# A change to a kernel

A Trainium2 kernel in Tile. Each change is traced through the code before it is run; then its result is given, and at the end why.

## The inputs

From the reference program:

~~~python
D_MODEL = 1024
BATCH = 1
SEQ = 512
DEPTH = 1
RET_HEADS = 4
RET_DK = 128
RET_DV = 256
RET_CHUNK = 128
ROPE_BASE = 10000.0
ATT_PATTERNS = ((128, 1), (512, 4), (2048, 16))
ATT_GROUPS = 3
ATT_HEADS_PER_GROUP = 4
ATT_HEADS = ATT_GROUPS * ATT_HEADS_PER_GROUP
ATT_DH = 128
ATT_QBLOCK = 128
REL_BUCKETS = 32
REL_MAX_EXACT = REL_BUCKETS // 2
REL_MAX_DIST = 2048
N_EXPERTS = 32
TOP_K = 4
D_EXPERT = D_MODEL
SWIGLU_LIMIT = 7.0
SWIGLU_ALPHA = 1.702
MOE_BLOCK = 128
EPS = 1e-6
GN_EPS = 1e-5
RET_QK_W = RET_HEADS * RET_DK
RET_V_W = RET_HEADS * RET_DV
ATT_W = ATT_HEADS * ATT_DH
ATT_OUT_W = ATT_HEADS_PER_GROUP * ATT_DH
IN_SPLITS = (RET_QK_W, RET_QK_W, RET_V_W, RET_V_W, ATT_W, ATT_W, ATT_W, D_MODEL, D_MODEL)
IN_W = 9728
kernel_name = "hybrid_retention_dilated_moe_block"
_drawn_inputs = setup_inputs
def setup_inputs(seed: int = 0) -> dict:
    key = jax.random.key(seed)
    ks = jax.random.split(key, 20)
    D, L, E, F = D_MODEL, DEPTH, N_EXPERTS, D_EXPERT
    nrm = jax.random.normal
    f32 = jnp.float32
    return {
        "x": nrm(ks[0], (BATCH, SEQ, D), f32),
        "c": nrm(ks[1], (BATCH, D), f32),
        "w_ada": nrm(ks[2], (L, D, 6 * D), f32) * (0.5 * D ** -0.5),
        "b_ada": nrm(ks[3], (L, 6 * D), f32) * 0.02,
        "g_mix": 1.0 + 0.02 * nrm(ks[4], (L, D), f32),
        "w_in": nrm(ks[5], (L, D, IN_W), f32) * D ** -0.5,
        "rel_bias": nrm(ks[6], (REL_BUCKETS, ATT_HEADS), f32) * 0.2,
        "w_ret_o": nrm(ks[7], (L, RET_V_W, D), f32) * RET_V_W ** -0.5,
        "w_att_o": nrm(ks[8], (L, ATT_OUT_W, D), f32) * ATT_OUT_W ** -0.5,
        "w_o": nrm(ks[9], (L, D, D), f32) * D ** -0.5,
        "g_ffn": 1.0 + 0.02 * nrm(ks[10], (L, D), f32),
        "w_router": nrm(ks[11], (L, D, E), f32) * D ** -0.5,
        "b_router": nrm(ks[12], (L, E), f32) * 0.01,
        "w_mlp1": nrm(ks[13], (L, E, D, 2 * F), f32) * D ** -0.5,
        "b_mlp1": nrm(ks[14], (L, E, 2 * F), f32) * 0.01,
        "w_mlp2": nrm(ks[15], (L, E, F, D), f32) * F ** -0.5,
        "b_mlp2": nrm(ks[16], (L, E, D), f32) * 0.01,
        "g_final": 1.0 + 0.02 * nrm(ks[17], (D,), f32),
    }
def setup_inputs(seed=0):
    import zlib
    import numpy as np
    out = dict(_drawn_inputs(seed))
    spreads = {}
    factors = {'g_mix': 5.731,
     'rel_bias': 5.897,
     'g_ffn': 3.877,
     'b_router': 6.305,
     'b_mlp1': 8.0,
     'b_mlp2': 64.0,
     'g_final': 8.449}
    for name, (base, spread) in spreads.items():
        noise = np.random.default_rng([zlib.crc32(name.encode()), seed]).standard_normal(out[name].shape)
        drawn = base * np.exp(spread * noise) if base else spread * noise
        out[name] = __import__('jax').numpy.asarray(drawn.astype(out[name].dtype))
    for name, factor in factors.items():
        out[name] = (out[name] * factor).astype(out[name].dtype)
    return out
~~~

## The kernel

This version passes the check below. Parts that the changes do not touch are left out, as marked.

~~~python
import math
from contextlib import ExitStack
import numpy as np
import concourse.bass as bass
import concourse.tile as tile
import concourse.bacc as bacc
from concourse import mybir
from concourse.bass import ds
F32 = mybir.dt.float32
F32R = mybir.dt.float32r
BF = mybir.dt.bfloat16
I32 = mybir.dt.int32
U32 = mybir.dt.uint32
AF = mybir.ActivationFunctionType
OP = mybir.AluOpType
AX = mybir.AxisListType
PSUM = bass.MemoryType.PSUM
P = 128
D = 1024
S = 512
KC = 8
NT = 4
E = 32
CAP = 96
F2 = 2048
EPS = 1e-6
GN_EPS = 1e-5
SCALE = 128 ** -0.5
NEG = -1e30
RQ, RK, RV, RG, AQ, AK, AV, GA, GB = 0, 512, 1024, 2048, 3072, 4608, 6144, 7680, 8704
NRA = 3
NRB = 5
NRC = 4
LH = 6
LL = 4
POOL_SET = (3, 11, 19)
ROWS = S + P
def _bucket(dist):
    dist = np.asarray(dist, np.int32)
    ratio = np.log(np.maximum(dist, 1).astype(np.float32) / np.float32(16)) / np.float32(math.log(2048 / 16))
    large = 16 + (ratio * np.float32(16)).astype(np.int32)
    large = np.minimum(large, 31)
    return np.where(dist < 16, dist, large)
def _constants():
    c = {}
    pos = np.arange(S, dtype=np.float32)
    inv = (np.float32(10000.0) ** (-np.arange(64, dtype=np.float32) / np.float32(64))).astype(np.float32)
    ang = (pos[None, :] * inv[:, None]).astype(np.float32)
    cos, sin = np.cos(ang).astype(np.float32), np.sin(ang).astype(np.float32)
    c["k_rope"] = np.stack([np.concatenate([cos, cos]), np.concatenate([sin, -sin])], 1)
    j = np.arange(P)[:, None]
    x = np.arange(S)[None, :]
    dec = []
    for h in range(4):
# ... lines 55 to 58 left out
    def put(base, t, dist, valid):
        if valid:
            oh[int(_bucket(dist)), base + t] = 1.0
        else:
            oh[32, base + t] = 1.0
    for t in range(384):
        d = 255 - t
        put(0, t, max(d, 0), 0 <= d <= 128)
    for t in range(256):
        m = 127 - t
        put(384, t, 4 * max(m, 0), m >= 0)
        put(640, t, 4 * max(m, 0), m >= 0 and m % 4 == 0)
    c["k_bucket"] = oh
    c["k_flip"] = np.ascontiguousarray(np.eye(P, dtype=np.float32)[::-1])
    m = np.zeros((P, 420), np.float32)
    m[:, 0:128] = np.eye(P)
    m[:, 128:256] = (np.arange(P)[:, None] < np.arange(P)[None, :])
    m[:, 256:352] = np.arange(1, 97)[None, :]
    m[:, 352:384] = np.arange(32)[None, :]
    m[:, 384] = np.arange(P)
    m[:, 385] = S + np.arange(P)
    m[:, 386] = -(S + np.arange(P))
    m[:, 387] = np.arange(P) % 32
    m[:64, 388:420] = np.tile(np.eye(32), (2, 1))
    c["k_misc"] = m
    return c
def body(tc, a, out, dbg=None, stop=None):
    nc = tc.nc
    V, A, G, PE, SP = nc.vector, nc.scalar, nc.gpsimd, nc.tensor, nc.sync
    dbg = dbg or {}
    top = ExitStack()
    cp = top.enter_context(tc.tile_pool(name="const", bufs=1))
    wr = top.enter_context(tc.tile_pool(name="wr", bufs=NRA))
    hlx = ExitStack()
    hl = hlx.enter_context(tc.tile_pool(name="hl", bufs=6))
    def dram(ap, off, dims):
        return bass.AP(tensor=ap.tensor, offset=ap.offset + off, ap=dims)
    def bcast(ap, off, n, parts=P):
        return dram(ap, off, [[0, parts], [1, n]])
    misc = cp.tile([P, 420], F32, name="misc")
    SP.dma_start(misc, a["k_misc"])
    ident = misc[:, 0:128]
    ones_r = cp.tile([P, P], F32, name="ones_r")
    G.memset(ones_r, 1.0)
    mhalf = cp.tile([P, 1], F32, name="mhalf")
    G.memset(mhalf, -0.5)
    xn2 = nc.dram_tensor("s_h2", [ROWS, D], F32).ap()
    acc = nc.dram_tensor("s_acc", [ROWS, D], F32).ap()
    x1d = nc.dram_tensor("s_x1", [S, D], F32).ap()
    modr = nc.dram_tensor("s_mod", [1, 4096], F32).ap()
    btab = nc.dram_tensor("s_bias", [4, 896], F32).ap()
    stA = [nc.dram_tensor(f"s_sta{h}", [S, 2], F32).ap() for h in range(4)]
    stB = [nc.dram_tensor(f"s_stb{h}", [S, 2], F32).ap() for h in range(4)]
    wada, win = a["w_ada"], a["w_in"]
    def load_cols(src, ncols, col0, n, t, kc=KC, eng=SP):
        eng.dma_start(t, dram(src, col0, [[ncols, P], [P * ncols, kc], [1, n]]))
    rms_n = [0]
    def rms_cols(ss, n, eps, pool):
        r = pool.tile([P, 2], F32, name="rms")
        V.tensor_scalar(r[:, 0:1], ss, 1.0 / n, eps, op0=OP.mult, op1=OP.add)
        G.tensor_tensor(r[:, 1:2], r[:, 0:1], mhalf, op=OP.pow)
        return r[:, 1:2]
    p1 = ExitStack()
    psA = p1.enter_context(tc.tile_pool(name="psA", bufs=2, space=PSUM))
    attp = p1.enter_context(tc.tile_pool(name="attp", bufs=1, side="right", reuse_waits="tile"))
    ph = p1.enter_context(tc.tile_pool(name="hT", bufs=1, side="right", reuse_waits="tile"))
    hTh = ph.tile([P, KC, S], F32R, name="hTh")
    hTl = ph.tile([P, KC, S], F32R, name="hTl")
    cvec = cp.tile([P, KC], F32, name="cvec")
    SP.dma_start(cvec, a["c"].rearrange("o (k p) -> p (o k)", p=P))
    csig = cp.tile([P, KC], F32, name="csig")
    A.activation(csig, cvec, AF.Sigmoid)
    cs = cp.tile([P, KC], F32, name="cs")
    V.tensor_mul(cs, cvec, csig)
    def ada_acc(w, pool, n):
        ac = pool.tile([P, n], F32, name="ada_acc", bufs=2)
        V.tensor_scalar(ac, w[:, 0, :], cs[:, 0:1], None, op0=OP.mult)
        for kc in range(1, KC):
            V.scalar_tensor_tensor(ac, w[:, kc, :], cs[:, kc:kc + 1], ac, op0=OP.mult, op1=OP.add)
        return ac
    with ExitStack() as s0:
        p0 = s0.enter_context(tc.tile_pool(name="p0", bufs=1, side="right", reuse_waits="tile"))
        xin = p0.tile([P, NT, D], F32, name="xin")
        xv = a["x"].rearrange("o (t p) d -> p (o t) d", p=P)
        for t in range(NT):
            SP.dma_start(xin[:, t], xv[:, t])
        bcol = p0.tile([P, 16], F32, name="bcol")
        G.dma_start(bcol, dram(a["b_ada"], 0, [[1, P], [P, 16]]))
        gcol = p0.tile([P, KC], F32, name="gcol")
        G.dma_start(gcol, dram(a["g_mix"], 0, [[1, P], [P, KC]]))
        pm = psA.tile([P, 512], F32, name="pm", tag="pt")
        for i in range(4):
            w = p0.tile([P, KC, 256], F32, name="w_ada", bufs=5)
            load_cols(wada, 6144, 1024 + 256 * i, 256, w)
            for nb in range(2):
                for kc in range(KC):
                    PE.matmul(pm[:, 2 * i + nb:2 * i + nb + 1], w[:, kc, nb * P:(nb + 1) * P], cs[:, kc:kc + 1],
                              start=(kc == 0), stop=(kc == KC - 1))
            w = p0.tile([P, KC, 256], F32, name="w_ada", bufs=5)
            load_cols(wada, 6144, 256 * i, 256, w)
            ac = ada_acc(w, p0, 256)
            for nb in range(2):
                PE.matmul(pm[:, 16 + 2 * i + nb:17 + 2 * i + nb], ac[:, nb * P:(nb + 1) * P], ones_r[:, 0:1],
                          start=True, stop=True)
        scol = p0.tile([P, KC], F32, name="scol")
        V.scalar_tensor_tensor(scol, pm[:, 0:8], 1.0, bcol[:, 8:16], op0=OP.add, op1=OP.add)
        gm = p0.tile([P, KC], F32, name="gm")
        V.tensor_mul(gm, scol, gcol)
        sh = p0.tile([P, KC], F32, name="sh")
        V.tensor_add(sh, pm[:, 16:24], bcol[:, 0:8])
        ssq = p0.tile([P, NT], F32, name="ssq")
        xn = p0.tile([P, NT, D], F32, name="xn")
        for t in range(NT):
            A.activation(xn[:, t], xin[:, t], AF.Square, accum_out=ssq[:, t:t + 1])
            r = rms_cols(ssq[:, t:t + 1], D, EPS, p0)
            V.tensor_scalar(xn[:, t], xin[:, t], r, None, op0=OP.mult)
        for kc in range(KC):
            pt = psA.tile([P, S], F32, name="pt", tag="pt")
            for t in range(NT):
                PE.transpose(pt[:, t * P:(t + 1) * P], xn[:, t, kc * P:(kc + 1) * P], ident)
            hf = p0.tile([P, S], F32, name="hf", bufs=2)
            V.tensor_scalar(hf, pt, gm[:, kc:kc + 1], sh[:, kc:kc + 1], op0=OP.mult, op1=OP.add)
            A.activation(hTh[:, kc], hf, AF.Copy)
            V.tensor_sub(hTl[:, kc], hf, hTh[:, kc].bitcast(F32))
    def split(w, n=1024):
        hi = hl.tile([P, n], F32R, name="w_hi", tag="hi")
        lo = hl.tile([P, n], F32R, name="w_lo", tag="lo")
        return hi, lo
    queue = []
    ready = {}
    def want(key, src, ncols, col0, kc=KC):
        queue.append((key, src, ncols, col0, kc))
    def fetch(key):
        while key not in ready:
            two = queue[:2]
            del queue[:2]
            t = wr.tile([P, 2, KC, P], F32, name="w_raw", tag="wr")
            for i, (k, src, ncols, col0, kc) in enumerate(two):
                SP.dma_start(t[:, i, :kc], dram(src, col0, [[ncols, P], [P * ncols, kc], [1, P]]))
                ready[k] = t[:, i, :kc]
        return ready.pop(key)
    def unit(key, mh, ml, kc=KC):
        raw = fetch(key)
        hi = hl.tile([P, KC, P], F32R, name="w_hi", tag="hi")
        lo = hl.tile([P, KC, P], F32R, name="w_lo", tag="lo")
        A.activation(hi[:, :kc], raw, AF.Copy)
        V.tensor_sub(lo[:, :kc], raw, hi[:, :kc].bitcast(F32))
        ps = psA.tile([P, S], F32, name="pp", tag="pp")
        for k in range(kc):
            PE.matmul(ps, hi[:, k], mh[:, k], start=(k == 0), stop=False)
            PE.matmul(ps, hi[:, k], ml[:, k], start=False, stop=False)
            PE.matmul(ps, lo[:, k], mh[:, k], start=False, stop=(k == kc - 1))
        return ps
# ... lines 212 to 227 left out
    atH = attp.tile([P, 4, S], F32R, name="atH")
    atL = attp.tile([P, 4, S], F32R, name="atL")
    s1 = ExitStack()
    p1c = s1.enter_context(tc.tile_pool(name="p1c", bufs=1, side="right", reuse_waits="tile"))
    p1w = s1.enter_context(tc.tile_pool(name="p1w", bufs=2, side="right", reuse_waits="tile"))
    bias = p1c.tile([P, 4, 512], F32, name="bias")
    with ExitStack() as sb:
        pb = sb.enter_context(tc.tile_pool(name="pb", bufs=1, side="right", reuse_waits="tile"))
        rel = pb.tile([33, 12], F32, name="rel")
        G.memset(rel, NEG)
        G.dma_start(rel[0:32], a["rel_bias"])
        bk = pb.tile([33, 896], F32, name="bk")
        G.dma_start(bk, a["k_bucket"])
        bv = pb.tile([4, 896], F32, name="bv")
        for g, (c0, n) in enumerate(((0, 384), (384, 256), (640, 256))):
            pv = psA.tile([P, S], F32, name="pv", tag="pt")
            PE.matmul(pv[:4, :n], rel[:, 4 * g:4 * g + 4], bk[:, c0:c0 + n], start=True, stop=True)
            V.tensor_copy(bv[:, c0:c0 + n], pv[:4, :n])
        G.dma_start(btab, bv)
        bf = pb.tile([P, 4, 512], F32, name="bf")
        for c0, n, o in ((0, 256, 0), (384, 128, 256), (640, 128, 384)):
            G.dma_start(bf[:, :, o:o + n], dram(btab, c0, [[1, P], [896, 4], [1, n]]))
        flip = pb.tile([P, P], F32, name="flip")
        G.dma_start(flip, a["k_flip"])
        for h in range(4):
            pv = psA.tile([P, S], F32, name="pv", tag="pt")
            PE.matmul(pv, flip, bf[:, h], start=True, stop=True)
            V.tensor_copy(bias[:, h], pv)
    def p_order(ap):
        return ap.rearrange("p (a t) -> p t a", t=4)
    for h in range(4):
        qT, kT, vv = [], [], []
        for g in range(3):
            ps = unit((AQ, g, h), hTh, hTl)
            q = p1w.tile([P, S], F32, name=f"q{g}")
# ... lines 263 to 267 left out
        for g in range(3):
            ps = unit((AK, g, h), hTh, hTl)
            k = p1w.tile([P, S], F32, name=f"k{g}")
# ... lines 271 to 275 left out
        s = p1w.tile([P, 8, 256], F32, name="s", bufs=1)
        G.memset(s[:, 0, 0:P], NEG)
        for n in range(NT):
            if n % 2 == 0:
                ps = psA.tile([P, 2, 256], F32, name="sc", tag="ps")
# ... lines 281 to 286 left out
        for T in range(NT):
            if T % 2 == 0:
                ps = psA.tile([P, 2, 256], F32, name="sc", tag="ps")
# ... lines 290 to 293 left out
        st = p1w.tile([P, 8, 2], F32, name="st")
        V.tensor_reduce(st[:, :, 0], s, axis=AX.X, op=OP.max, negate=True)
        for i in range(8):
            A.activation(s[:, i], s[:, i], AF.Exp, bias=st[:, i, 0:1], accum_out=st[:, i, 1:2])
        G.dma_start(dram(stA[h], 0, [[2, P], [256, 4], [1, 2]]), st[:, 0:4])
        G.dma_start(dram(stB[h], 0, [[8, P], [2, 4], [1, 2]]), st[:, 4:8])
        so = p1w.tile([P, 8, 2], F32, name="so")
        G.dma_start(so[:, 0:4], dram(stB[h], 0, [[2, P], [256, 4], [1, 2]]))
        G.dma_start(so[:, 4:8], dram(stA[h], 0, [[8, P], [2, 4], [1, 2]]))
        mn = p1w.tile([P, 8], F32, name="mn")
        V.tensor_tensor(mn, st[:, :, 0], so[:, :, 0], op=OP.min)
        ex = p1w.tile([P, 2, 8], F32, name="ex")
# ... lines 306 to 308 left out
        lw = p1w.tile([P, 2, 8], F32, name="lw")
# ... lines 310 to 313 left out
        f = p1w.tile([P, 8], F32, name="f")
        V.tensor_mul(f, ex[:, 0], lw[:, 1])
        for g in range(3):
            ps = unit((AV, g, h), hTh, hTl)
            vT = p1w.tile([P, S], F32, name="vT")
            if g:
                A.activation(vT.rearrange("p (t a) -> p t a", t=4), p_order(ps), AF.Copy)
            else:
                A.activation(vT, ps, AF.Copy)
            pt = psA.tile([P, NT, P], F32, name="pt", tag="pt")
            for t in range(NT):
                PE.transpose(pt[:, t], vT[:, t * P:(t + 1) * P], ident)
            v = p1w.tile([P, NT, P], F32, name=f"v{g}")
            A.activation(v, pt, AF.Copy)
            vv.append(v)
        for i in range(8):
            V.tensor_scalar(s[:, i], s[:, i], f[:, i:i + 1], None, op0=OP.mult)
        blocks = []
        for n in range(NT):
# ... lines 333 to 338 left out
        po = psA.tile([P, S], F32, name="po", tag="po")
        pview = p_order(po)
        for b0 in range(0, len(blocks), 4):
            grp = blocks[b0:b0 + 4]
            pt = psA.tile([P, NT, P], F32, name="pt", tag="pt")
            for i, (si, b, _, _, _) in enumerate(grp):
                PE.transpose(pt[:, i], s[:, si, b * P:(b + 1) * P], ident)
            pT = p1w.tile([P, NT, P], F32, name="pT")
            if (b0 // 4) % 2:
                A.activation(pT[:, :len(grp)], pt[:, :len(grp)], AF.Copy)
            else:
                V.tensor_copy(pT[:, :len(grp)], pt[:, :len(grp)])
            for i, (_, _, v, kind, t) in enumerate(grp):
                o = po[:, t * P:(t + 1) * P] if kind == "n" else pview[:, t]
                k = b0 + i
                PE.matmul(o, v, pT[:, i], start=(k == 0), stop=(k == len(blocks) - 1), skip_group_check=True)
        A.activation(atH[:, h], po, AF.Copy)
        V.tensor_sub(atL[:, h], po, atH[:, h].bitcast(F32))
    s1.close()
# ... lines 358 to 360 left out
    rp = p1.enter_context(tc.tile_pool(name="rp", bufs=1, side="right", reuse_waits="tile"))
    rtH = rp.tile([P, KC, S], F32R, name="rtH")
    rtL = rp.tile([P, KC, S], F32R, name="rtL")
    s2 = ExitStack()
    p2c = s2.enter_context(tc.tile_pool(name="p2c", bufs=1, side="right", reuse_waits="tile"))
    p2w = s2.enter_context(tc.tile_pool(name="p2w", bufs=2, side="right", reuse_waits="tile"))
    rope = p2c.tile([P, 2, S], F32, name="rope")
    G.dma_start(rope, a["k_rope"])
    dec = p2c.tile([P, 4, S], F32, name="dec")
    G.dma_start(dec, a["k_decay"])
    z = wr.tile([P, D], F32, name="z", tag="wr")
# ... lines 372 to 375 left out
    def gates(h, yn):
        for c in range(2):
            ps = unit((RG, h, c), hTh, hTl)
            sg = p2w.tile([P, S], F32, name="sg")
            A.activation(sg, ps, AF.Sigmoid)
            V.tensor_mul(sg, sg, ps)
            pt = psA.tile([P, NT, P], F32, name="pt", tag="pt")
            for t in range(NT):
                PE.transpose(pt[:, t], yn[:, t, c * P:(c + 1) * P], ident)
            V.tensor_mul(sg, sg, pt.rearrange("p a b -> p (a b)"))
            A.activation(rtH[:, 2 * h + c], sg, AF.Copy)
            V.tensor_sub(rtL[:, 2 * h + c], sg, rtH[:, 2 * h + c].bitcast(F32))
    prev = None
    for h in range(4):
        rot = []
        for base in (RQ, RK):
            ps = unit((base, h), hTh, hTl)
            r = p2w.tile([P, S], F32, name=f"r{base}")
            tmp = p2w.tile([P, S], F32, name="rtmp")
# ... lines 395 to 400 left out
        v = p2w.tile([P, NT, 256], F32, name="rv")
        for c in range(2):
            ps = unit((RV, h, c), hTh, hTl)
            vT = p2w.tile([P, S], F32, name="rvT", bufs=1)
            A.activation(vT, ps, AF.Copy)
            pt = psA.tile([P, NT, P], F32, name="pt", tag="pt")
            for t in range(NT):
                PE.transpose(pt[:, t], vT[:, t * P:(t + 1) * P], ident)
            A.activation(v[:, :, c * P:(c + 1) * P], pt, AF.Copy)
        sT = []
        for j in range(NT):
            n = S - j * P
            ps = psA.tile([P, S], F32, name="rs", tag="ps")
            PE.matmul(ps[:, :n], rk[:, j * P:(j + 1) * P], rq[:, j * P:], start=True, stop=True)
            t = p2w.tile([P, n], F32, name=f"sT{j}", bufs=1)
            V.tensor_mul(t, ps[:, :n], dec[:, h, :n])
            sT.append(t)
        yn = p2w.tile([P, NT, 256], F32, name="yn")
        for i in range(NT):
            if i % 2 == 0:
                po = psA.tile([P, 2, 256], F32, name="y", tag="po")
# ... lines 422 to 424 left out
            bs = p2w.tile([P, 6], F32, name="bs")
            V.bn_stats(bs, y)
            mv = p2w.tile([P, 4], F32, name="mv")
            V.bn_aggr(mv[:, 0:2], bs)
            V.tensor_scalar(mv[:, 2:3], mv[:, 1:2], 1.0, GN_EPS, op0=OP.mult, op1=OP.add)
            G.tensor_tensor(mv[:, 3:4], mv[:, 2:3], mhalf, op=OP.pow)
            V.tensor_scalar(yn[:, i], y, mv[:, 0:1], mv[:, 3:4], op0=OP.subtract, op1=OP.mult)
        gates(h, yn)
    s2.close()
# ... lines 434 to 437 left out
    mp = mpx.enter_context(tc.tile_pool(name="mp", bufs=1))
    mw = s3.enter_context(tc.tile_pool(name="mw", bufs=2, side="right", reuse_waits="tile"))
    mgH = mp.tile([P, KC, S], F32R, name="mgH")
    mgL = mp.tile([P, KC, S], F32R, name="mgL")
    for m in range(KC):
        ps = unit((GB, m), hTh, hTl)
        sb_ = mw.tile([P, S], F32, name="sgb", bufs=1)
        A.activation(sb_, ps, AF.Sigmoid)
        ps = unit((GA, m), hTh, hTl)
        sa_ = mw.tile([P, S], F32, name="sga")
        A.activation(sa_, ps, AF.Sigmoid)
        ps = unit(("wb", m), atH, atL, 4)
        V.tensor_mul(sb_, sb_, ps)
        ps = unit(("wa", m), rtH, rtL)
        V.tensor_mul(sa_, sa_, ps)
        V.tensor_add(sa_, sa_, sb_)
        A.activation(mgH[:, m], sa_, AF.Copy)
        V.tensor_sub(mgL[:, m], sa_, mgH[:, m].bitcast(F32))
        for half in range(2):
            i = 2 * m + half
            w = wr.tile([P, KC, 256], F32, name="w_ada", tag="wr")
            load_cols(wada, 6144, 2048 + 256 * i, 256, w)
            ac = ada_acc(w, mw, 256)
            br = mw.tile([1, 256], F32, name="brow")
            G.dma_start(br, dram(a["b_ada"], 2048 + 256 * i, [[1, 1], [1, 256]]))
            V.tensor_add(ac[0:1], ac[0:1], br)
            pb_ = psA.tile([P, S], F32, name="pb", tag="pt")
            PE.matmul(pb_[0:1, :256], ones_r[:, 0:1], ac, start=True, stop=True)
            r, cc = divmod(i, 4)
            if r == 2:
                gf = mw.tile([1, 256], F32, name="gf")
                G.dma_start(gf, dram(a["g_ffn"], cc * 256, [[1, 1], [1, 256]]))
                V.scalar_tensor_tensor(br, pb_[0:1, :256], 1.0, gf, op0=OP.add, op1=OP.mult)
            else:
                V.tensor_copy(br, pb_[0:1, :256])
            G.dma_start(dram(modr, 256 * i, [[1, 1], [1, 256]]), br)
    if "mg" in dbg:
        SP.dma_start(dbg["mg"].rearrange("(h p) t -> p h t", p=P), mgH.bitcast(F32))
        SP.dma_start(dbg["rows"], bcast(modr, 0, 4096))
    s3.close()
    p1.close()
    mx = ExitStack()
    wb = mx.enter_context(tc.tile_pool(name="wrB", bufs=NRB, side="right", reuse_waits="tile"))
    rt = mx.enter_context(tc.tile_pool(name="rt", bufs=1, side="right", reuse_waits="tile"))
    rk1 = rt.tile([P, NT, E], F32, name="rk1")
    aux = rt.tile([P, NT, E, 6], BF, name="aux")
    selb = rt.tile([P, NT, E], BF, name="selb")
    trib = rt.tile([P, 2, P], BF, name="trib")
    V.tensor_copy(trib[:, 0], misc[:, 128:256])
    V.memset(trib[:, 1], 1.0)
    V.tensor_copy(aux[:, :, :, 0], misc[:, 384:385].to_broadcast([P, NT * E]).rearrange("p (t e) -> p t e", t=NT))
    for t in range(NT):
        G.memset(aux[:, t, :, 1], float(P * t))
    G.memset(aux[:, :, :, 2], 1.0)
    s4 = ExitStack()
    psB = s4.enter_context(tc.tile_pool(name="psB", bufs=2, space=PSUM, reuse_waits="tile"))
    q1 = s4.enter_context(tc.tile_pool(name="q1", bufs=1, side="right", reuse_waits="tile"))
    q2 = s4.enter_context(tc.tile_pool(name="q2", bufs=2, side="right", reuse_waits="tile"))
    hl2 = mpx.enter_context(tc.tile_pool(name="hl2", bufs=2, reuse_waits="tile"))
    wo = []
    for kc in range(KC):
        if kc % 2 == 0:
            w = wr.tile([P, 2, D], F32, name="w_o", tag="wr")
            SP.dma_start(w, dram(a["w_o"], kc * P * D, [[D, P], [P * D, 2], [1, D]]))
        pl = hl if kc < 6 else hl2
        hi = pl.tile([P, D], F32R, name="wo_hi", tag="hi")
        lo = pl.tile([P, D], F32R, name="wo_lo", tag="lo")
        A.activation(hi, w[:, kc % 2], AF.Copy)
        V.tensor_sub(lo, w[:, kc % 2], hi.bitcast(F32))
        wo.append((hi, lo))
    rows3 = q1.tile([P, 3, D], F32, name="rows3")
    for i in range(3):
        G.dma_start(rows3[:, i], bcast(modr, i * D, D))
    gtA, shF, gF = (rows3[:, i] for i in range(3))
    mcol = q1.tile([P, 2, KC], F32, name="mcol")
    G.dma_start(mcol, dram(modr, D, [[1, P], [D, 2], [P, KC]]))
    wrt = q1.tile([P, KC, E], F32, name="wrt")
    G.dma_start(wrt, a["w_router"].rearrange("o (k p) e -> p (o k) e", p=P))
    brt = q1.tile([P, E], F32, name="brt")
    G.dma_start(brt, bcast(a["b_router"], 0, E))
    pl = psB.tile([P, E], F32, name="pl", tag="ms")
    for kc in range(KC):
        PE.matmul(pl, mcol[:, 0, kc:kc + 1].to_broadcast([P, P]), wrt[:, kc], start=(kc == 0), stop=(kc == KC - 1))
    V.tensor_add(brt, pl, brt)
    wrg = q1.tile([P, KC, E], F32, name="wrg")
    V.tensor_tensor(wrg, wrt, mcol[:, 1, :, None].to_broadcast([P, KC, E]), op=OP.mult)
    iota32 = misc[:, 352:384]
    def residual(t):
        rows_t = slice(t * P, (t + 1) * P)
        xt = q2.tile([P, D], F32, name="xt")
        SP.dma_start(xt, a["x"][0, rows_t])
        x1 = q2.tile([P, D], F32, name="x1")
        x1T = q2.tile([P, KC, P], F32, name="x1T", bufs=1)
        ss = q2.tile([P, 4], F32, name="ss")
        pl = psB.tile([P, E], F32, name="pl", tag="ms")
        for n in range(2):
            c = slice(n * 512, (n + 1) * 512)
            o = psB.tile([P, 512], F32, name="o", tag="o", bufs=4)
            for kc in range(KC):
# ... lines 537 to 540 left out
            V.tensor_mul(x1[:, c], o, gtA[:, c])
            V.tensor_add(x1[:, c], x1[:, c], xt[:, c])
            pt = psB.tile([P, NT, P], F32, name="pt", tag="pt")
            for i in range(4):
                PE.transpose(pt[:, i], x1[:, n * 512 + i * P:n * 512 + (i + 1) * P], ident)
            A.activation(x1T[:, 4 * n:4 * n + 4], pt, AF.Copy)
            A.activation(xt[:, c], x1[:, c], AF.Square, accum_out=ss[:, n:n + 1])
            for kc in range(4 * n, 4 * n + 4):
                PE.matmul(pl, x1T[:, kc], wrg[:, kc], start=(kc == 0), stop=(kc == KC - 1))
        V.tensor_add(ss[:, 2:3], ss[:, 0:1], ss[:, 1:2])
        r = rms_cols(ss[:, 2:3], D, EPS, q2)
        lg = q2.tile([P, E], F32, name="lg", bufs=1)
        V.scalar_tensor_tensor(lg, pl, r, brt, op0=OP.mult, op1=OP.add)
        if "lg" in dbg:
            SP.dma_start(dbg["lg"][rows_t], lg)
        m8 = q2.tile([P, 8], F32, name="m8")
        V.max(m8, lg)
        i8 = q2.tile([P, 8], U32, name="i8")
        V.max_index(i8, m8, lg)
        i4 = q2.tile([P, 4], F32, name="i4")
        V.tensor_copy(i4, i8[:, :4])
        oh = q2.tile([P, 4, E], F32, name="oh4", bufs=1)
        V.tensor_tensor(oh, iota32[:, None, :].to_broadcast([P, 4, E]), i4[:, :, None].to_broadcast([P, 4, E]),
                        op=OP.is_equal)
        sel = q2.tile([P, E], F32, name="sel", bufs=1)
        V.tensor_reduce(sel, oh.rearrange("p k e -> p e k"), axis=AX.X, op=OP.add)
        V.tensor_copy(selb[:, t], sel)
        pr = psB.tile([P, E], F32, name="pr", tag="ms")
        for tt in range(t + 1):
            PE.matmul(pr, trib[:, 0 if tt == t else 1], selb[:, tt], start=(tt == 0), stop=(tt == t))
        V.scalar_tensor_tensor(rk1[:, t], pr, 1.0, sel, op0=OP.add, op1=OP.mult)
        nm = q2.tile([P, 2], F32, name="nm")
        V.tensor_scalar(nm[:, 0:1], m8[:, 0:1], -1.0, None, op0=OP.mult)
        e4 = q2.tile([P, 4], F32, name="e4")
        A.activation(e4, m8[:, :4], AF.Exp, bias=nm[:, 0:1], accum_out=nm[:, 1:2])
        V.reciprocal(nm[:, 0:1], nm[:, 1:2])
        V.tensor_tensor(oh, oh, e4[:, :, None].to_broadcast([P, 4, E]), op=OP.mult)
        gt = q2.tile([P, 2, E], F32, name="gt", bufs=1)
        V.tensor_reduce(gt[:, 1], oh.rearrange("p k e -> p e k"), axis=AX.X, op=OP.add)
        V.tensor_scalar(gt[:, 0], gt[:, 1], nm[:, 0:1], None, op0=OP.mult)
        V.tensor_copy(aux[:, t, :, 3], gt[:, 0])
        V.tensor_sub(gt[:, 1], gt[:, 0], aux[:, t, :, 3])
        V.tensor_copy(aux[:, t, :, 4], gt[:, 1])
        V.tensor_sub(aux[:, t, :, 5], gt[:, 1], aux[:, t, :, 4])
        SP.dma_start(x1d[rows_t], x1)
        V.scalar_tensor_tensor(xt, x1, r, gF, op0=OP.mult, op1=OP.mult)
        V.tensor_add(xt, xt, shF)
        SP.dma_start(xn2[rows_t], xt)
# ... lines 589 to 594 left out
    psC = s5.enter_context(tc.tile_pool(name="psC", bufs=2, space=PSUM, reuse_waits="tile"))
    hm = s5.enter_context(tc.tile_pool(name="hm", bufs=1, reuse_waits="tile"))
    wc = s5.enter_context(tc.tile_pool(name="wrC", bufs=NRC, side="right", reuse_waits="tile"))
    m1 = s5.enter_context(tc.tile_pool(name="m1", bufs=1, side="right", reuse_waits="tile"))
    m2 = s5.enter_context(tc.tile_pool(name="m2", bufs=2, side="right", reuse_waits="tile"))
    sel64 = m1.tile([64, E], F32R, name="sel64")
    V.tensor_copy(sel64, misc[:64, 388:420])
    bs = []
    for nm_, n in (("b_mlp1", F2), ("b_mlp2", D)):
        raw = wr.tile([64, n], F32, name="b_raw", tag="wr")
        for hh in range(2):
            G.dma_start(raw[32 * hh:32 * hh + 32], a[nm_][0])
        if n == F2:
            V.tensor_scalar(raw[:, 1::2], raw[:, 1::2], 1.0, None, op0=OP.add)
        b_ = m1.tile([64, n], F32R, name="b_hl" + nm_)
        V.tensor_copy(b_, raw)
# ... lines 611 to 616 left out
    def raw_tile():
        pl, tag = pools[ring[0] % len(pools)]
        ring[0] += 1
        return pl.tile([P, 2048], F32, name="w_moe", tag=tag)
    def high(src):
        hi = hm.tile([P, 1024], F32R, name="w_hi", bufs=LH + 2)
        A.activation(hi, src, AF.Copy)
        return hi
    def low(src, hi, pool):
        lo = hm.tile([P, 1024], F32R, name="w_lo", bufs=LL + 2)
        (G if pool else V).tensor_tensor(lo, src, hi.bitcast(F32), op=OP.subtract)
        return lo
    iota96 = misc[:, 256:352]
    def slot_hot(rk_e):
        oh = m2.tile([P, NT, CAP], BF, name="oh", bufs=1)
        V.tensor_tensor(oh, iota96[:, None, :].to_broadcast([P, NT, CAP]), rk_e[:, :, None].to_broadcast([P, NT, CAP]),
                        op=OP.is_equal)
        return oh
    def slot_sum(oh, aux_e):
        ps = psC.tile([CAP, 8], F32, name="psl", tag="sl", bufs=1)
        for t in range(NT):
            PE.matmul(ps[:, :6], oh[:, t], aux_e[:, t], start=(t == 0), stop=(t == NT - 1))
        return ps
    def slot_rows(ps):
        sl = m2.tile([CAP, 10], F32, name="sl")
        A.activation(sl[:, :6], ps[:, :6], AF.Copy)
        G.tensor_scalar(sl[:, 6:7], sl[:, 2:3], misc[:CAP, 386:387], misc[:CAP, 385:386], op0=OP.mult, op1=OP.add)
        G.tensor_add(sl[:, 7:8], sl[:, 0:1], sl[:, 1:2])
        idx = m2.tile([CAP, 1], I32, name="idx", bufs=4)
        G.tensor_add(sl[:, 9:10], sl[:, 6:7], sl[:, 7:8])
        G.tensor_copy(idx, sl[:, 9:10])
        xg = m2.tile([CAP, D], F32, name="xg")
        G.indirect_dma_start(out=xg, out_offset=None, in_=xn2,
                             in_offset=bass.IndirectOffsetOnAxis(ap=idx[:, :1], axis=0))
        G.tensor_add(sl[:, 8:9], sl[:, 3:4], sl[:, 4:5])
        gate = m2.tile([CAP, 1], F32, name="gate", bufs=4)
        G.tensor_add(gate, sl[:, 8:9], sl[:, 5:6])
        return idx, gate, xg
    def slots(rk_e, aux_e):
        return slot_rows(slot_sum(slot_hot(rk_e), aux_e))
    def turn_pe(xg, q):
        pt = psC.tile([P, 4, CAP], F32, name="pt", tag="pt", bufs=3)
        for i in range(4):
            c = 4 * q + i
            PE.transpose(pt[:, i], xg[:, c * P:(c + 1) * P], ident[:CAP, :CAP])
        return pt
    def turn_copy(pt, q, xh, xl):
        A.activation(xh[:, 4 * q:4 * q + 4], pt, AF.Copy)
        V.tensor_sub(xl[:, 4 * q:4 * q + 4], pt, xh[:, 4 * q:4 * q + 4].bitcast(F32))
    def x_tiles():
        xh = m2.tile([P, KC, CAP], F32R, name="xh")
        xl = m2.tile([P, KC, CAP], F32R, name="xl")
        return xh, xl
    def swiglu_a(u):
        gl = m2.tile([CAP, 256], F32, name="gl")
        V.tensor_scalar(gl, u[:, ::2], 7.0, None, op0=OP.min)
        ln = m2.tile([CAP, 256], F32, name="ln")
        V.tensor_scalar(ln, u[:, 1::2], 8.0, -6.0, op0=OP.min, op1=OP.max)
        sg = m2.tile([CAP, 256], F32, name="sg")
        A.activation(sg, gl, AF.Sigmoid, scale=1.702)
        return gl, ln, sg
    def swiglu_b(gl, ln, sg):
        G.tensor_mul(gl, gl, sg)
        av = m2.tile([CAP, 256], F32, name="av")
        G.tensor_mul(av, ln, gl)
        return av
    def finish(y, gate, idx):
        ys = m2.tile([CAP, D], F32, name="ys", bufs=1)
        for n in range(2):
            A.activation(ys[:, n * 512:(n + 1) * 512], y[n], AF.Copy, scale=gate)
        G.indirect_dma_start(out=acc, out_offset=bass.IndirectOffsetOnAxis(ap=idx[:, :1], axis=0), in_=ys,
                             in_offset=None, compute_op=OP.add)
    def overflow_list():
        pc = psC.tile([E, E], F32, name="pc", tag="pt", bufs=3)
        for t in range(NT):
            PE.matmul(pc, trib[:, 1, :E], selb[:, t], start=(t == 0), stop=(t == NT - 1))
        cn = m1.tile([E, 4, E], F32, name="cn")
        V.tensor_scalar(cn[:, 0], pc, float(CAP), None, op0=OP.is_gt)
        for b in range(2, 6):
            V.scalar_tensor_tensor(cn[:, 0], pc, float(b * CAP), cn[:, 0], op0=OP.is_gt, op1=OP.add)
        V.memset(cn[:, 2], 1.0)
        V.tensor_tensor_scan(cn[:, 1], cn[:, 2], cn[:, 0], 0.0, op0=OP.mult, op1=OP.add)
        V.tensor_scalar(cn[:, 2], cn[:, 1], misc[:E, 384:385], None, op0=OP.is_le)
        V.tensor_mul(cn[:, 3], cn[:, 2], cn[:, 1])
        le = m1.tile([E, 8], F32, name="le")
        V.tensor_reduce(le[:, 0:1], cn[:, 2], axis=AX.X, op=OP.add)
        V.tensor_reduce(le[:, 3:4], cn[:, 3], axis=AX.X, op=OP.max)
        V.tensor_sub(le[:, 4:5], misc[:E, 384:385], le[:, 3:4])
        V.tensor_scalar(le[:, 1:2], le[:, 4:5], 1.0, float(CAP), op0=OP.add, op1=OP.mult)
        V.tensor_copy(le[:, 2:3], cn[:, 1, E - 1:E])
        ld = nc.dram_tensor("s_list", [E, 3], F32).ap()
        G.dma_start(ld, le[:, 0:3])
        lb = m1.tile([P, E, 3], F32, name="lb")
        G.dma_start(lb.rearrange("p a b -> p (a b)"), bcast(ld, 0, 3 * E))
        li = m1.tile([1, E, 3], I32, name="li")
        V.tensor_copy(li, lb[0:1])
# ... lines 713 to 724 left out
    def load(i):
        kind, st, q = tiles[i]
        e, j = divmod(st, 4)
        w = raw_tile()
        if kind == "A":
            src = dram(w1, e * D * F2 + q * 2 * P * F2 + j * 512, [[F2, P], [P * F2, 4], [1, 512]])
            SP.dma_start(w.rearrange("p (k n) -> p k n", k=4), src)
        else:
            src = dram(w2, e * D * D + j * 2 * P * D, [[D, P], [P * D, 2], [1, D]])
            SP.dma_start(w.rearrange("p (k n) -> p k n", k=2), src)
        loaded[i] = w
    def part(i):
        return loaded[i // 2][:, (i % 2) * 1024:(i % 2) * 1024 + 1024]
    def prep_hi(i):
        if i < len(order):
            his[i] = high(part(i))
            if i % 24 in POOL_SET:
                los[i] = low(part(i), his[i], True)
    def prep_lo(i):
        if i >= len(order):
            return
        if i % 24 not in POOL_SET:
            los[i] = low(part(i), his[i], False)
        if i % 2:
            del loaded[i // 2]
            if i // 2 + len(pools) < len(tiles):
                load(i // 2 + len(pools))
# ... lines 752 to 754 left out
    X = {}
    SL = {0: slots(rk1[:, :, 0], aux[:, :, 0])}
# ... lines 757 to 760 left out
    with tc.manual_schedule():
# ... lines 762 to 765 left out
        for i, (kind, st, q) in enumerate(order):
            e, j = divmod(st, 4)
            hi, lo = his.pop(i), los.pop(i)
            if kind == "A":
                if q == 0:
                    S_ = state[st] = {}
                    S_["u"] = psC.tile([CAP, 512], F32, name="u", tag="u")
                    PE.matmul(S_["u"], sel64[:, e:e + 1].to_broadcast([64, CAP]), b1s[:, j * 512:(j + 1) * 512],
                              start=True, stop=False)
                    if j == 0:
                        state["y", e] = [psC.tile([CAP, 512], F32, name="y", tag="y") for _ in range(2)]
# ... lines 777 to 784 left out
                if q == 1 and st:
                    B_ = state[st - 1]
                    B_["pt"] = psC.tile([P, 2, CAP], F32, name="pt", tag="pt", bufs=3)
# ... lines 788 to 798 left out
            else:
                y = state["y", e]
                B_ = state[st]
# ... lines 802 to 810 left out
            if kind == "A":
                if q == 2 and st:
                    B_ = state[st - 1]
                    B_["ah"] = m2.tile([P, 2, CAP], F32R, name="ah")
                    B_["al"] = m2.tile([P, 2, CAP], F32R, name="al")
# ... lines 816 to 825 left out
            else:
                if st + 1 < nstep:
                    N_ = state[st + 1]
# ... lines 829 to 834 left out
                if st == nstep - 2 and q == 1:
                    B_ = state[st + 1]
                    B_["pt"] = psC.tile([P, 2, CAP], F32, name="pt", tag="pt", bufs=3)
                    for k in range(2):
                        PE.transpose(B_["pt"][:, k], B_["av"][:, k * P:(k + 1) * P], ident[:CAP, :CAP])
                    B_["ah"] = m2.tile([P, 2, CAP], F32R, name="ah")
                    B_["al"] = m2.tile([P, 2, CAP], F32R, name="al")
# ... lines 842 to 844 left out
    with tc.For_i(0, extra) as it:
        ev = nc.values_load(li[0:1, ds(it, 1), 0:1], min_val=0, max_val=E - 1)
        bo = m1.tile([P, 1], F32, name="bo")
        V.tensor_copy(bo, lb[:, ds(it, 1), 1:2])
        rke = m1.tile([P, NT], F32, name="rke")
        V.tensor_scalar(rke, rk1[:, :, ds(ev, 1)].rearrange("p t o -> p (t o)"), bo, None, op0=OP.subtract)
        axe = m1.tile([P, NT, 6], BF, name="axe")
        V.tensor_copy(axe, aux[:, :, ds(ev, 1), :].rearrange("p t o c -> p t (o c)"))
        idx, gate, xg = slots(rke, axe)
        bb1 = wr.tile([1, F2], F32, name="bb1", tag="wr")
        SP.dma_start(bb1, a["b_mlp1"][0, ds(ev, 1)])
        V.tensor_scalar(bb1[:, 1::2], bb1[:, 1::2], 1.0, None, op0=OP.add)
        bb2 = wr.tile([1, D], F32, name="bb2", tag="wr")
        SP.dma_start(bb2, a["b_mlp2"][0, ds(ev, 1)])
        xT = wr.tile([P, KC, CAP], F32, name="xT", tag="wr")
        for q in range(2):
            pt = psC.tile([P, 4, CAP], F32, name="pt", tag="pt", bufs=3)
# ... lines 862 to 865 left out
        y = [psC.tile([CAP, 512], F32, name="y", tag="y") for _ in range(2)]
        for j in range(4):
            u = psC.tile([CAP, 512], F32, name="u", tag="u")
            PE.matmul(u, ones_r[0:1, :CAP], bb1[:, j * 512:(j + 1) * 512], start=True, stop=False)
            for hf in range(2):
                w = wb.tile([P, 4, 512], F32, name="w_x1", tag="wb")
# ... lines 872 to 876 left out
            pt = psC.tile([P, 2, CAP], F32, name="pt", tag="pt", bufs=3)
            for i in range(2):
                PE.transpose(pt[:, i], av[:, i * P:(i + 1) * P], ident[:CAP, :CAP])
            aT = m2.tile([P, 2, CAP], F32, name="aT", bufs=1)
            V.tensor_copy(aT, pt)
            w = wb.tile([P, 2, D], F32, name="w_x2", tag="wb")
# ... lines 883 to 890 left out
    gl2 = wr.tile([P, 2, D], F32, name="gl2", tag="wr")
    G.dma_start(gl2[:, 0], bcast(modr, 3 * D, D))
    G.dma_start(gl2[:, 1], bcast(a["g_final"], 0, D))
    for t in range(NT):
        at = wb.tile([P, 2, D], F32, name="at", tag="wb")
# ... lines 896 to 899 left out
        ss = m2.tile([P, 1], F32, name="ss")
# ... lines 901 to 907 left out
_INS = ["x", "c", "w_ada", "b_ada", "g_mix", "w_in", "rel_bias", "w_ret_o", "w_att_o", "w_o", "g_ffn", "w_router",
        "b_router", "w_mlp1", "b_mlp1", "w_mlp2", "b_mlp2", "g_final"]
def kernel(**inputs):
# ... lines 911 to 915 left out
    for k, v in arrays.items():
        aps[k[3:] if k.startswith("in_") else k] = nc.dram_tensor(
            k, v.shape, mybir.dt.from_np(v.dtype), kind="ExternalInput").ap()
    out = nc.dram_tensor("out_0_dram", (1, S, D), F32, kind="ExternalOutput").ap()
# ... lines 920 to 924 left out
~~~

## The check

Each version is built for the chip and then run in the instruction-level simulator with its race detector on. The run must end, and the outputs must be finite and agree with the reference within bounds. A version can fail by a data race, a semaphore race, a deadlock, NaN or inf, wrong values, a read of memory that it has not written, or a refusal by the build. The simulator fills memory that was never written with NaN and refuses most reads of bytes that still belong to an earlier tile. Tile gives a tile its slot at its first write; tiles of one tag take their slots in the order in which the code first writes them, while other ready work may be reordered; a deadlock over slots is found when the kernel is built.

## Change 1, to the kernel above

~~~diff
--- before.py
+++ after.py
@@ -102,6 +102,9 @@
     G.memset(ones_r, 1.0)
     mhalf = cp.tile([P, 1], F32, name="mhalf")
     G.memset(mhalf, -0.5)
+    wrt = cp.tile([P, KC, E], F32, name="wrt")
+    brt = cp.tile([P, E], F32, name="brt")
+    wrg = cp.tile([P, KC, E], F32, name="wrg")
     xn2 = nc.dram_tensor("s_h2", [ROWS, D], F32).ap()
     acc = nc.dram_tensor("s_acc", [ROWS, D], F32).ap()
     x1d = nc.dram_tensor("s_x1", [S, D], F32).ap()
@@ -146,7 +149,19 @@
         G.dma_start(bcol, dram(a["b_ada"], 0, [[1, P], [P, 16]]))
         gcol = p0.tile([P, KC], F32, name="gcol")
         G.dma_start(gcol, dram(a["g_mix"], 0, [[1, P], [P, KC]]))
-        pm = psA.tile([P, 512], F32, name="pm", tag="pt")
+        ssq = p0.tile([P, NT], F32, name="ssq")
+        xnT = p0.tile([P, KC, S], F32, name="xnT")
+        for t in range(NT):
+            xn = p0.tile([P, D], F32, name="xn", bufs=2)
+            A.activation(xn, xin[:, t], AF.Square, accum_out=ssq[:, t:t + 1])
+            r = rms_cols(ssq[:, t:t + 1], D, EPS, p0)
+            V.tensor_scalar(xn, xin[:, t], r, None, op0=OP.mult)
+            for q in range(2):
+                pt = psA.tile([P, 4, P], F32, name="pt", tag="pt")
+                for i in range(4):
+                    PE.transpose(pt[:, i], xn[:, (4 * q + i) * P:(4 * q + i + 1) * P], ident)
+                A.activation(xnT[:, 4 * q:4 * q + 4, t * P:(t + 1) * P], pt, AF.Copy)
+        pm = psA.tile([P, 512], F32, name="pm", tag="ps")
         for i in range(4):
             w = p0.tile([P, KC, 256], F32, name="w_ada", bufs=5)
             load_cols(wada, 6144, 1024 + 256 * i, 256, w)
@@ -166,20 +181,10 @@
         V.tensor_mul(gm, scol, gcol)
         sh = p0.tile([P, KC], F32, name="sh")
         V.tensor_add(sh, pm[:, 16:24], bcol[:, 0:8])
-        ssq = p0.tile([P, NT], F32, name="ssq")
-        xn = p0.tile([P, NT, D], F32, name="xn")
-        for t in range(NT):
-            A.activation(xn[:, t], xin[:, t], AF.Square, accum_out=ssq[:, t:t + 1])
-            r = rms_cols(ssq[:, t:t + 1], D, EPS, p0)
-            V.tensor_scalar(xn[:, t], xin[:, t], r, None, op0=OP.mult)
         for kc in range(KC):
-            pt = psA.tile([P, S], F32, name="pt", tag="pt")
-            for t in range(NT):
-                PE.transpose(pt[:, t * P:(t + 1) * P], xn[:, t, kc * P:(kc + 1) * P], ident)
-            hf = p0.tile([P, S], F32, name="hf", bufs=2)
-            V.tensor_scalar(hf, pt, gm[:, kc:kc + 1], sh[:, kc:kc + 1], op0=OP.mult, op1=OP.add)
-            A.activation(hTh[:, kc], hf, AF.Copy)
-            V.tensor_sub(hTl[:, kc], hf, hTh[:, kc].bitcast(F32))
+            A.activation(hTh[:, kc], xnT[:, kc], AF.Identity, bias=sh[:, kc:kc + 1], scale=gm[:, kc:kc + 1])
+            V.tensor_scalar(xnT[:, kc], xnT[:, kc], gm[:, kc:kc + 1], sh[:, kc:kc + 1], op0=OP.mult, op1=OP.add)
+            (G if kc in (3, 6) else V).tensor_tensor(hTl[:, kc], xnT[:, kc], hTh[:, kc].bitcast(F32), op=OP.subtract)
     def split(w, n=1024):
         hi = hl.tile([P, n], F32R, name="w_hi", tag="hi")
         lo = hl.tile([P, n], F32R, name="w_lo", tag="lo")
@@ -364,6 +369,8 @@
     s2 = ExitStack()
     p2c = s2.enter_context(tc.tile_pool(name="p2c", bufs=1, side="right", reuse_waits="tile"))
     p2w = s2.enter_context(tc.tile_pool(name="p2w", bufs=2, side="right", reuse_waits="tile"))
+    G.dma_start(wrt, a["w_router"].rearrange("o (k p) e -> p (o k) e", p=P))
+    G.dma_start(brt, bcast(a["b_router"], 0, E))
     rope = p2c.tile([P, 2, S], F32, name="rope")
     G.dma_start(rope, a["k_rope"])
     dec = p2c.tile([P, 4, S], F32, name="dec")
@@ -509,19 +516,15 @@
     for i in range(3):
         G.dma_start(rows3[:, i], bcast(modr, i * D, D))
     gtA, shF, gF = (rows3[:, i] for i in range(3))
-    mcol = q1.tile([P, 2, KC], F32, name="mcol")
+    mcol = cp.tile([P, 2, KC], F32, name="mcol")
     G.dma_start(mcol, dram(modr, D, [[1, P], [D, 2], [P, KC]]))
-    wrt = q1.tile([P, KC, E], F32, name="wrt")
-    G.dma_start(wrt, a["w_router"].rearrange("o (k p) e -> p (o k) e", p=P))
-    brt = q1.tile([P, E], F32, name="brt")
-    G.dma_start(brt, bcast(a["b_router"], 0, E))
-    pl = psB.tile([P, E], F32, name="pl", tag="ms")
-    for kc in range(KC):
-        PE.matmul(pl, mcol[:, 0, kc:kc + 1].to_broadcast([P, P]), wrt[:, kc], start=(kc == 0), stop=(kc == KC - 1))
-    V.tensor_add(brt, pl, brt)
-    wrg = q1.tile([P, KC, E], F32, name="wrg")
-    V.tensor_tensor(wrg, wrt, mcol[:, 1, :, None].to_broadcast([P, KC, E]), op=OP.mult)
     iota32 = misc[:, 352:384]
+    def router_consts():
+        V.tensor_tensor(wrg, wrt, mcol[:, 1, :, None].to_broadcast([P, KC, E]), op=OP.mult)
+        pl = psB.tile([P, E], F32, name="pl", tag="ms")
+        for kc in range(KC):
+            PE.matmul(pl, mcol[:, 0, kc:kc + 1].to_broadcast([P, P]), wrt[:, kc], start=(kc == 0), stop=(kc == KC - 1))
+        V.tensor_add(brt, pl, brt)
     def residual(t):
         rows_t = slice(t * P, (t + 1) * P)
         xt = q2.tile([P, D], F32, name="xt")
@@ -529,10 +532,11 @@
         x1 = q2.tile([P, D], F32, name="x1")
         x1T = q2.tile([P, KC, P], F32, name="x1T", bufs=1)
         ss = q2.tile([P, 4], F32, name="ss")
-        pl = psB.tile([P, E], F32, name="pl", tag="ms")
         for n in range(2):
             c = slice(n * 512, (n + 1) * 512)
             o = psB.tile([P, 512], F32, name="o", tag="o", bufs=4)
+            if t == 0 and n == 1:
+                router_consts()
             for kc in range(KC):
                 hi, lo = (g[:, c] for g in wo[kc])
                 PE.matmul(o, mgH[:, kc, rows_t], hi, start=(kc == 0), stop=False)
@@ -546,6 +550,8 @@
             A.activation(x1T[:, 4 * n:4 * n + 4], pt, AF.Copy)
             A.activation(xt[:, c], x1[:, c], AF.Square, accum_out=ss[:, n:n + 1])
             for kc in range(4 * n, 4 * n + 4):
+                if kc == 0:
+                    pl = psB.tile([P, E], F32, name="pl", tag="ms")
                 PE.matmul(pl, x1T[:, kc], wrg[:, kc], start=(kc == 0), stop=(kc == KC - 1))
         V.tensor_add(ss[:, 2:3], ss[:, 0:1], ss[:, 1:2])
         r = rms_cols(ss[:, 2:3], D, EPS, q2)
@@ -668,9 +674,9 @@
         xl = m2.tile([P, KC, CAP], F32R, name="xl")
         return xh, xl
     def swiglu_a(u):
-        gl = m2.tile([CAP, 256], F32, name="gl")
+        gl = m2.tile([CAP, 256], F32, name="gl", bufs=1)
         V.tensor_scalar(gl, u[:, ::2], 7.0, None, op0=OP.min)
-        ln = m2.tile([CAP, 256], F32, name="ln")
+        ln = m2.tile([CAP, 256], F32, name="ln", bufs=1)
         V.tensor_scalar(ln, u[:, 1::2], 8.0, -6.0, op0=OP.min, op1=OP.max)
         sg = m2.tile([CAP, 256], F32, name="sg")
         A.activation(sg, gl, AF.Sigmoid, scale=1.702)
~~~

### Trace

1. The hunks, in order.
 - (a) `wrt`, `brt` and `wrg` become tiles of the `const` pool `cp`: 1024, 128 and 1024 bytes a partition.
 - (b) The norm of `x` moves ahead of the modulation matmuls. It uses `xn` with `bufs=2`, a transposed copy `xnT` [P, 8, 512], PSUM tag `pt`, and `pm` moves to tag `ps`.
 - (c) The old norm, transpose and `hf` loop goes. `hTh` now comes from an `AF.Identity` activation with pointer scale and bias; `xnT` is scaled in place; `hTl` is a subtraction on V, or on G for kc 3 and 6.
 - (d) The DMAs into `wrt` and `brt` move to the start of the retention phase `s2`.
 - (e) `mcol` moves to `cp`; the router arithmetic moves into `router_consts()`, still using PSUM tag `ms`.
 - (f) In `residual`, the early `pl` allocation goes, and `router_consts()` is called under `if t == 0 and n == 1:`.
 - (g) `pl` is allocated at `kc == 0`, inside the logits loop.
 - (h) `gl` and `ln` in `swiglu_a` get `bufs=1`.

2. Space in the first phase, where the new tiles live beside five `w_ada` slots. The printed pools give:
 - `wr`: 3 x 8192 = 24576.
 - `hl`: 6 x (4096 + 4096) = 49152.
 - `attp`: 2 x 8192 = 16384.
 - `hT`: 2 x 16384 = 32768.
 - `p0`: `xin` 16384, `xnT` 16384, `xn` 2 x 4096 = 8192, `w_ada` 40960, `ada_acc` 2048, and about 256 for the small columns, which is 84224.
 - `const`, with tiles rounded to 32 bytes: 1696 + 512 + 4 x 32 + 1024 + 128 + 1024 + 64 = 4576.

 The sum is 211680 against about 208 KiB (about 212,800), so about 1,100 bytes remain over the printed tiles. In the expert phase `const` grows by 2240 and `gl`, `ln` shrink by 2048 together, a net 192 bytes. The total there cannot be formed from the printed lines.

3. PSUM in hunk (b). `psA` has tags `pt`, `pp`, `ps` and `po` with two slots each, one bank a slot, so eight banks as before. `pm` takes a `ps` slot, and the next writer of `ps` is the attention score code, after `sh` has read `pm[:, 16:24]`. Do the matmuls in `pm` disturb each other? Each `start` clears the written bits of the whole bank and not the data, as the Trainium skill's PSUM page states. Every eight-matmul column chain ends before the next `start`, and TensorE writes land in issue order. Finished columns keep their data. This closes.

4. The transposes, trip by trip. At t=0, q=0 the four transposes read `xn[:, 0:512]` and fill `pt[:, 0..3]`, 512 fp32 columns, one bank. The copy goes to `xnT[:, 0:4, 0:128]`. At t=2, q=1 columns 512..1023 go to `xnT[:, 4:8, 256:384]`. At t=3, q=1 the last block goes to `xnT[:, 4:8, 384:512]`. Together the eight copies cover all of `xnT`. The third `xn` reuses the first slot once its transposes are done, which the tile dependency tracking orders.

5. Hunk (c). `hTh[:, kc]` is `Identity(gm * xnT + sh)`, with [P, 1] scale and bias in SBUF, both legal on ScalarE. The in-place V write of `xnT[:, kc]` follows that read, and Tile tracks the write after read. ScalarE's affine rounds once while VectorE's two operations may round otherwise. Does that hurt? `hTl` is taken as `xnT[:, kc]` minus the value actually stored in `hTh`, so the pair still sums to the V result. For kc 3 and 6 the subtraction on G touches SBUF only. No fault here.

6. Hunks (d) and (e): who writes each name? `wrt` and `brt` are written whole by their two G DMAs, `mcol` whole by its DMA from `modr`. `wrg` has one writer in the printed code: `V.tensor_tensor(wrg, wrt, mcol[:, 1, :, None]...)`, now inside `router_consts`. Defining the function issues nothing. Its only printed call is in `residual`, under `if t == 0 and n == 1:`.

7. Does any read of `wrg` precede that call? The reader is `PE.matmul(pl, x1T[:, kc], wrg[:, kc], start=(kc == 0), stop=(kc == KC - 1))`, in `for kc in range(4 * n, 4 * n + 4):`. Its indentation puts it inside `for n in range(2):`. By hand for t=0:
 - n=0: `o` is allocated; the condition is false, so no call. The `o` matmuls run, `x1[:, 0:512]` is formed, `x1T[:, 0:4]` is filled. At kc=0 `pl` is allocated. Then kc=0, 1, 2, 3 read `wrg[:, 0]` to `wrg[:, 3]`.
 - n=1: the condition is true; only now is `wrg` written, and `brt` completed.
 - kc=4..7 then read written columns.

 The four reads of the first trip precede the sole write of `wrg` in program order.

8. Could scheduling rescue it? Tile derives dependencies from access history in program order. The n=0 matmul can depend only on earlier writers of `wrg`, of which there are none; the later V write becomes a write after read and waits behind it. Reordering other ready work cannot put the write first. The calls of `residual` lie in lines left out, but the diff adds no call to `router_consts` before them. If t=0 were not first, the reads would come earlier still.

9. Was it so before? The removed line `V.tensor_tensor(wrg, ...)` stood at phase level, before `residual` was defined, so every read followed it. The move took that order away for n=0 of t=0.

10. The rest of (f) and (g). The completed `brt` is read only after both halves, in `scalar_tensor_tensor(lg, pl, r, brt, ...)`, so its update at n=1 is in time. The `pl` inside `router_consts` is a local name and takes the second of two `ms` slots; the outer `pl`, allocated at n=0, is not overwritten. Its chain stays open across the call, but in another bank. No second fault.

11. Hunk (h). With one slot, the next `gl` must wait for the last read of the previous one, in `swiglu_b`: `G.tensor_mul(gl, gl, sg)` and `G.tensor_mul(av, ln, gl)`. The order of these calls under `manual_schedule` is in lines left out, so a slot deadlock there is neither shown nor excluded.

12. Weighing. The reads of `wrg[:, 0:4]` before any write are certain on every schedule. They touch a tile without content, which the simulator would hold as NaN or the tools refuse as an unwritten read. A refusal over space or a slot deadlock from (h) is only possible and would come at build. NaN in the logits is the same fault seen later. The forecast is a read of memory that was never written.

Verdict before the run: it reads memory that it has not written, or goes out of bounds (chance of passing: 3 in 100).

### Result

The version read memory that it had not written, or went out of bounds.

~~~text
RuntimeError: Attempt to read data for sbuf tensor wrg_72 (id: 11) accessed memory that's uninitialized
~~~

## Trying a fix

Step 7 found this fault. The message's sbuf tensor `wrg_72` (id 11) is the `wrg` of that step: the logits matmuls at t=0, n=0 read it before `router_consts()` runs at n=1. The call must come before those reads, so it moves to n=0.

~~~diff
--- before.py
+++ after.py
@@ -536,5 +536,5 @@
             c = slice(n * 512, (n + 1) * 512)
             o = psB.tile([P, 512], F32, name="o", tag="o", bufs=4)
-            if t == 0 and n == 1:
+            if t == 0 and n == 0:
                 router_consts()
             for kc in range(KC):
~~~

At t=0, n=0 `wrg` is written before its first read, and `brt` is still completed once, before `lg`. The `ms` tag keeps its order: the helper's `pl`, the outer `pl`, then `pr`. No tile grows. The build already reached the simulator, which speaks against a space refusal or a slot deadlock over `gl` and `ln`. Wrong values or a race further on, hidden by the early stop, remain the risk. Chance of passing: 90 in 100.

The patched version passed the check.

The pass confirms that the call at n=0 precedes the first reads of `wrg`, and it bears out no second fault; the patched version was not run on a chip. The patch cures the fault, but gives up issuing the router matmuls after the first half's `o` matmuls. A call between those and the logits loop would keep that. "The `ms` tag keeps its order" is false against the failing version, where the outer `pl` came first.

## Why change 1 failed

The deciding rule is that a read must follow the write in program order, because Tile takes dependencies from the order in which the code issues accesses. The kernel before the change was protected by writing `wrg` at phase level, ahead of `residual`.

A chip would be harmed (not run): half of the first tile's logit contraction would use whatever bytes the slot held, so its logits and expert choice could not be trusted.

The trace in hindsight. Steps 7 and 8 decided it, and both hold: the n=0 trip taken by hand, and reordering ruled out as a rescue. Step 2's sum recounts to 211680 of about 212,800, leaving about 1,100.

The message comes from the simulator run, which follows the build, so neither step 11's slot deadlock over `gl` and `ln` nor step 2's unformed expert-phase total stopped the build. The patched version keeps both parts and passed. Step 8 left the calls of `residual` unseen, but its argument does not need them.

Step 10's order of the two `pl` tiles belongs to the failing version. In the patched version the `pl` inside `router_consts` is first written before the outer one, and two `ms` slots still serve both.

To carry over. When set-up code moves into a function called from inside a loop, find the earliest trip that reads each tile it writes and check that the call precedes that read in program order.
